# A change to a kernel

A Trainium2 kernel in Tile for eight cores. Each change is traced through the code before it is run; then its result is given, and at the end why.

## The inputs

From the reference program:

~~~python
D_MODEL = 1024
BATCH = 1
SEQ = 512
DEPTH = 2
CHUNK = 64
N_MIXERS = 4
N_A = len(range(0, DEPTH, N_MIXERS))
N_B = len(range(1, DEPTH, N_MIXERS))
N_C = len(range(2, DEPTH, N_MIXERS))
N_D = len(range(3, DEPTH, N_MIXERS))
EPS = 1e-6
Q_BLOCK = 128
MLA_HEADS = 16
MLA_NOPE = 64
MLA_ROPE = 32
MLA_QK = MLA_NOPE + MLA_ROPE
MLA_V = 64
MLA_Q_RANK = 384
MLA_KV_RANK = 256
ROPE_BASE = 10000.0
ML_HEADS = 4
ML_QK = D_MODEL // 8
ML_V = D_MODEL // 4
GATE_CAP = 15.0
GLA_HEADS = 4
GLA_K = D_MODEL // 8
GLA_V = D_MODEL // 4
GLA_GATE_RANK = 16
GLA_TAU = 16.0
CONV_WIDTH = 31
D_FF = 4 * D_MODEL
kernel_name = 'hybrid_streaming_encoder_block'
~~~

The reference program's inputs, by name, type and shape, before any split over the cores:

~~~text
x: bfloat16 [1, 512, 1024]
norm_mix: bfloat16 [2, 1024]
norm_ffn: bfloat16 [2, 1024]
mla_w_dq: bfloat16 [1, 1024, 384]
mla_q_norm: bfloat16 [1, 384]
mla_w_uq: bfloat16 [1, 384, 1536]
mla_w_dkv: bfloat16 [1, 1024, 288]
mla_kv_norm: bfloat16 [1, 256]
mla_w_ukv: bfloat16 [1, 256, 2048]
mla_q_gain: bfloat16 [1, 96]
mla_k_gain: bfloat16 [1, 96]
mla_w_o: bfloat16 [1, 1024, 1024]
mlstm_w_in: bfloat16 [1, 1024, 3072]
mlstm_w_if: bfloat16 [1, 1024, 8]
mlstm_b_if: bfloat16 [1, 8]
mlstm_head_norm: bfloat16 [1, 1024]
mlstm_w_o: bfloat16 [1, 1024, 1024]
gla_w_in: bfloat16 [0, 1024, 3072]
gla_w_a1: bfloat16 [0, 1024, 16]
gla_w_a2: bfloat16 [0, 16, 512]
gla_b_a: bfloat16 [0, 512]
gla_head_norm: bfloat16 [0, 1024]
gla_w_o: bfloat16 [0, 1024, 1024]
conv_w_pw1: bfloat16 [0, 1024, 2048]
conv_b_pw1: bfloat16 [0, 2048]
conv_w_dw: bfloat16 [0, 31, 1024]
conv_b_dw: bfloat16 [0, 1024]
conv_ln_g: bfloat16 [0, 1024]
conv_ln_b: bfloat16 [0, 1024]
conv_w_pw2: bfloat16 [0, 1024, 1024]
conv_b_pw2: bfloat16 [0, 1024]
ffn_w1: bfloat16 [2, 1024, 4096]
ffn_w2: bfloat16 [2, 4096, 1024]
~~~

## The kernel

This version passes the check below. Lines that stand in the diff are not repeated here, as marked.

~~~python
import numpy as np
import ml_dtypes
from concourse import mybir
import concourse.bass as bass
BF = mybir.dt.bfloat16
F16 = mybir.dt.float16
F32 = mybir.dt.float32
F32R = mybir.dt.float32r
ACT = mybir.ActivationFunctionType
ALU = mybir.AluOpType
AX = mybir.AxisListType
G8 = [list(range(8))]
ALL = ("core_a", "core_b", "hbm")
EPS = 1e-6
SYNC = mybir.DependencyInfo(mybir.DependencyClass.Sync, mybir.DependencyReason.DATA)
def input_shard_spec():
    return {
        "x": (None, ALL, None),
        "mla_w_uq": (None, None, ALL),
        "mla_w_ukv": (None, None, ALL),
        "ffn_w1": (None, None, ALL),
        "ffn_w2": (None, ALL, None),
    }
def _tables():
    half = 16
    inv = (10000.0 ** (-np.arange(half, dtype=np.float32) / np.float32(half))).astype(np.float32)
    ang = np.arange(512, dtype=np.float32)[:, None] * inv[None, :]
    cos, sin = np.cos(ang).T.astype(np.float32), np.sin(ang).T.astype(np.float32)
    cc = np.concatenate([cos, cos], 0)
    ss = np.concatenate([-sin, sin], 0)
# ... lines 31 to 41 stand in the diff
    c16[64:128, 0] = 1.0
    c16[0:64, 1, 0:64] = 1.0
    c16[64:128, 1, 64:128] = 1.0
    c16[64:96, 2] = 1.0
    pm = np.zeros((32, 160), np.float32)
    for c in range(96):
        pm[c % 32, c] = 1.0
    for c in range(64):
        pm[(c + 16) % 32, 96 + c] = 1.0
    return np.ascontiguousarray(qt), np.ascontiguousarray(kt), sel.astype(np.float16), tri, c16, pm
KEEP = ("x_sb", "wdq", "wdkv", "wuq", "wukv", "wq", "wkn", "wo0", "wo1", "w1_", "w2_", "win", "qtab", "qtg", "ones", "x1", "x2", "x3", "sm", "rows", "xT", "vt", "xof", "fo")
def kernel(tc, ins, outs):
    nc = tc.nc
    out = outs[0]
    qt_np, kt_np, sel_np, tri_np, c16_np, pm_np = _tables()
    qt_d = nc.inline_tensor(qt_np)
    kt_d = nc.inline_tensor(kt_np)
    sel_d = nc.inline_tensor(sel_np)
    f_d = nc.inline_tensor(np.concatenate([np.eye(128, dtype=np.float32), tri_np], 1))
    c16_d = nc.inline_tensor(c16_np)
    pm_d = nc.inline_tensor(pm_np)
    idb_d = nc.inline_tensor(np.eye(128).astype(ml_dtypes.bfloat16))
    with (
        tc.sbuf_pool(name="sb", bufs=1) as sb,
        tc.sbuf_pool(name="sc", bufs=1) as sc,
        tc.psum_pool(name="ps", bufs=7) as pp,
        tc.psum_pool(name="pw", bufs=1) as pw,
        tc.manual_schedule(engines={mybir.EngineType.PE}),
    ):
        def T(shape, dt, name):
            n = int(np.prod(shape[1:])) * (4 if dt in (F32, F32R) else 2)
            if name.startswith(KEEP) or n > 8192 or n <= 512:
                return sb.tile(shape, dt, name=name)
            if n > 2048:
                return sc.tile(shape, dt, name=name, tag="big", bufs=4)
            return sc.tile(shape, dt, name=name, tag="mid", bufs=20)
        def P(shape=(128, 512), dt=F32, name="b"):
            return pp.tile(list(shape), dt, name=name, tag="b")
        mm = nc.tensor.matmul
        V = nc.vector
        A = nc.scalar.activation
        def dma(o, i, after=None, eng=None):
            d = (eng or nc.sync).dma_start(out=o, in_=i)
            if after is not None:
                tc.add_manual_dep(d.ins, after.ins.name, SYNC, reason="load order")
            return d
        def kview(w):
            return w.rearrange("(k p) f -> p k f", p=128)
        x_sb = T([64, 1024], BF, "x_sb")
        dma(x_sb[:], ins["x"][0])
        gq = nc.gpsimd
        rowsA = T([16, 128], BF, "rowsA")
        dma(rowsA[:], ins["norm_mix"][:, :].rearrange("a (k f) -> (a k) f", f=128), eng=nc.scalar)
        idb = sb.tile([128, 128], BF, name="idb")
        dma(idb[:], idb_d[:, :])
        wdkv = T([128, 8, 288], BF, "wdkv")
        dma(wdkv[:], kview(ins["mla_w_dkv"][0]))
        wdq = T([128, 8, 384], BF, "wdq")
        dma(wdq[:], kview(ins["mla_w_dq"][0]))
        sm = T([1, 232], BF, "sm")
        dma(sm[:, 0:96], ins["mla_q_gain"][0:1, :], eng=gq)
        dma(sm[:, 112:208], ins["mla_k_gain"][0:1, :], eng=gq)
        rowsB = T([37, 128], BF, "rowsB")
        V.memset(rowsB[:], 0.0)
        dma(rowsB[32:35], ins["mla_q_norm"][0].rearrange("(k f) -> k f", f=128), eng=gq)
        dma(rowsB[35:37], ins["mla_kv_norm"][0].rearrange("(k f) -> k f", f=128), eng=gq)
        dma(rowsB[0:16], ins["norm_ffn"][:, :].rearrange("a (k f) -> (a k) f", f=128), eng=gq)
        dma(sm[:, 224:232], ins["mlstm_b_if"][0:1, :], eng=gq)
        pm = T([32, 160], F32, "pm")
        dma(pm[:], pm_d[:, :])
        pid = nc.sync.partition_id()
        head = nc.s_assert_within(pid >> 1, 0, 3, skip_runtime_bounds_check_because="the core index is below 8")
        ktab = T([64, 2, 64], F32, "ktab")
        dma(ktab[:], kt_d[bass.ds(pid, 1)].rearrange("o p c f -> (o p) c f"))
        sm2 = T([1, 128], BF, "sm2")
        dma(sm2[:], ins["mlstm_head_norm"][0:1, bass.ds(pid * 128, 128)])
        c16s = T([128, 3, 128], F16, "c16s")
        dma(c16s[:], c16_d[:, :, :])
        wukv = T([128, 2, 256], BF, "wukv")
        dma(wukv[:], kview(ins["mla_w_ukv"][0]))
        wuq = T([128, 3, 192], BF, "wuq")
        dma(wuq[:], kview(ins["mla_w_uq"][0]))
        qtab = T([128, 512], F32, "qtab")
# ... lines 125 to 139 stand in the diff
        wrm = sb.tile([128, 512], BF, name="wrm")
        V.memset(wrm[:], 0.0)
        eps = T([128, 1], F32, "eps")
# ... lines 143 to 148 stand in the diff
        V.memset(msk[0:1, 1, 0:64], -1e30)
        ones_f = sb.tile([128, 512], F32, name="ones_f")
        nc.gpsimd.memset(ones_f[:], 1.0)
        wps = pw.tile([128, 512], F32, name="wps")
        def warm(n):
            for _ in range(n):
                mm(wps[:], ones_b[:], wrm[:], start=True, stop=True)
        def gb(c, n=64):
            return c.unsqueeze(2).to_broadcast([128, c.shape[1], n])
        def bm(t, n):
            return t.unsqueeze(1).to_broadcast([t.shape[0], n, t.shape[1]])
        def rstd_from(ms, out_t, n, scale):
            A(out_t, ms, ACT.Ln, bias=eps[0:n], scale=scale)
            A(out_t, out_t, ACT.Exp, scale=-0.5)
        def coll(outs_, n=1):
            return tc.collective(replica_groups=G8, shared_outs=outs_, sems=n)
        def bc(cc, s, o, i, pat, gather):
# ... lines 166 to 188 stand in the diff
            nc.tensor.transpose(xtp[:, k, :], x_sb[:, k * 128:(k + 1) * 128], idb[0:64, 0:64])
        xT = T([128, 8, 64], F32, "xT")
        V.tensor_copy(xT[:], xtp[:])
        colp = P((128, 16), BF)
        nc.tensor.transpose(colp[:], rowsA[:], idb[0:16, 0:16])
# ... lines 194 to 207 stand in the diff
        wuv = wuq[:].rearrange("p k (h c) -> p k h c", h=2)
        wkvv = wukv[:].rearrange("p k (h c) -> p k h c", h=2)
        wkn = T([128, 2, 2, 64], BF, "wkn")
        warm(8)
        krp0 = P((32, 64))
        for k in range(8):
            mm(krp0[:], wdkv[:, k, 256:288], hn0[:, k, :], start=k == 0, stop=k == 7)
        krs0 = T([32, 64], F32, "krs0")
        V.tensor_copy(krs0[:], krp0[:])
        dn = P((128, 5, 64))
        for m in (3, 4, 0, 1, 2):
            for k in range(8):
                w = wdq[:, k, m * 128:(m + 1) * 128] if m < 3 else wdkv[:, k, (m - 3) * 128:(m - 2) * 128]
                mm(dn[:, m, :], w, hn0[:, k, :], start=k == 0, stop=k == 7)
            if m == 4:
                krp = P((96, 2, 64))
                mm(krp[:, 0, :], pm[:, 0:96], krs0[:], start=True, stop=True)
                mm(krp[0:64, 1, :], pm[:, 96:160], krs0[:], start=True, stop=True)
                for r, o, a, n in ((0, 0, 64, 32), (0, 32, 80, 32), (0, 64, 0, 64), (1, 0, 176, 32), (1, 32, 176, 32),
                                   (1, 64, 112, 64), (2, 0, 192, 32), (2, 32, 192, 32), (3, 0, 224, 8)):
                    mm(scp[o:o + n, r:r + 1], sm[:, a:a + n], ones_b[0:1, 0:1], start=True, stop=True, tile_position=(0, o))
                mm(scp[:, 4:5], sm2[:], ones_b[0:1, 0:1], start=True, stop=True)
                colq = P((128, 37), BF)
                nc.tensor.transpose(colq[:], rowsB[:], idb[0:37, 0:37])
                col = T([128, 37], F32, "col")
                V.tensor_copy(col[:], colq[:])
                g_ffn = [col[:, 0:8], col[:, 8:16]]
        V.tensor_copy(sc_[0:64, 0:3], scp[0:64, 0:3])
        V.tensor_copy(sc_[64:128, 0:2], scp[64:128, 0:2])
        V.tensor_copy(sc_[0:8, 3:4], scp[0:8, 3:4])
        V.tensor_copy(sc_[:, 4:5], scp[:, 4:5])
        qgk = T([128, 1], F32, "qgk")
        V.tensor_copy(qgk[0:64], sc_[0:64, 0:1])
        V.tensor_tensor(qgk[64:128], sc_[64:128, 0:1], sc_[64:128, 1:2], ALU.mult)
        ktg = T([64, 2, 64], F32, "ktg")
        V.tensor_scalar(ktg[:, 0], ktab[:, 0], sc_[0:64, 1:2], None, ALU.mult)
        V.tensor_scalar(ktg[:, 1], ktab[:, 1], sc_[0:64, 2:3], None, ALU.mult)
        pay = T([128, 6, 64], F16, "pay")
        V.memset(pay[96:128, 5, :], 0.0)
        k1 = T([64, 64], F32, "k1")
        k2 = T([64, 64], F32, "k2")
        V.tensor_tensor(k1[:], krp[0:64, 0], ktg[:, 0], ALU.mult)
        V.tensor_tensor(k2[:], krp[0:64, 1], ktg[:, 1], ALU.mult)
        V.tensor_tensor(pay[0:64, 5], k1[:], k2[:], ALU.add)
        A(pay[64:96, 5], krp[64:96, 0], ACT.Square, scale=0.125)
        GA = T([128, 6, 512], F16, "GA")
        GAv = GA[:].rearrange("p c (r f) -> p c r f", r=8)
        with coll([GA[:]]) as cc:
            dsq = T([128, 5, 64], BF, "dsq")
            A(dsq[:], dn[:], ACT.Square)
            dms = P((128, 2, 64))
            for m in range(2):
                mm(dms[:, 1, :], ones_b[:], dsq[:, 3 + m, :], start=m == 0, stop=m == 1)
            for m in range(3):
                mm(dms[:, 0, :], ones_b[:], dsq[:, m, :], start=m == 0, stop=m == 2)
            drs = T([128, 2, 64], F32, "drs")
            A(drs[:, 0], dms[:, 0], ACT.Ln, bias=eps[:], scale=1.0 / 384)
            A(drs[:, 1], dms[:, 1], ACT.Ln, bias=eps[:], scale=1.0 / 256)
            A(drs[:], drs[:], ACT.Exp, scale=-0.5)
            dng = T([128, 5, 64], F32, "dng")
            V.tensor_tensor(dng[:], dn[:], gb(col[:, 32:37]), ALU.mult)
            V.tensor_tensor(pay[:, 0:3], dng[:, 0:3], bm(drs[:, 0], 3), ALU.mult)
            V.tensor_tensor(pay[:, 3:5], dng[:, 3:5], bm(drs[:, 1], 2), ALU.mult)
            inc = bc(cc, 0, GAv, pay[:], "R p c f -> S p c R f", True)
            cc.wait_inc(cc.sems[0], inc, acquire=[GA[:]])
        for o, a, n in ((64, 0, 64), (0, 64, 32), (32, 80, 16), (48, 64, 16)):
            V.tensor_copy(wq[:, :, :, o:o + n], wuv[:, :, :, a:a + n])
        V.tensor_copy(wkn[:], wkvv[:, :, :, 0:64])
        qtg = T([128, 512], F32, "qtg")
        V.tensor_scalar(qtg[:], qtab[:], qgk[:], None, ALU.mult)
        vt = T([128, 4, 2, 128], F16, "vt")
        nc.gpsimd.memset(vt[:, :, 0, 64:128], 1.0)
        nc.gpsimd.memset(vt[:, :, 1, 0:64], 1.0)
        warm(12)
        knp = P()
# ... lines 283 to 315 stand in the diff
        A(krs[:], kln[:], ACT.Exp, scale=-0.5)
# ... lines 317 to 338 stand in the diff
            mm(st[:, j * 128:(j + 1) * 128], msk[:, 0, :], msk[:, 1, :], start=False, stop=False)
            for i in range(j, 4):
                mm(st[:, i * 128:(i + 1) * 128], nms[h][:, i:i + 1].to_broadcast([128, 128]), idb[:], start=False, stop=i == 3)
            pt = T([128, 512], BF, f"pt{h}{j}")
            A(pt[:, j * 128:512], st[:, j * 128:512], ACT.Exp)
            pts[h][j] = pt
        oT = T([128, 512], F16, "oT")
        ops = [None, None]
        def pv(h, js):
            if ops[h] is None:
# ... lines 349 to 447 stand in the diff
                if m not in ys:
                    ys[m] = P()
                for k in ks:
                    mm(ys[m][:], w2s[i][:, k, m * 128:(m + 1) * 128], us[:, k, :], start=k == 0, stop=k == 3)
                if 3 in ks:
                    if m % 2:
                        A(part[:, m, :], ys[m][:], ACT.Copy)
                    else:
                        V.tensor_copy(part[:, m, :], ys[m][:])
            def y_send(pc):
                inc = bc(cc, pc, recv[:, pc], part[:, 2 * pc:2 * pc + 2, :].rearrange("p m (s f) -> p m s f", s=8), "R p m S f -> S p R m f", False)
                cc.wait_inc(cc.sems[pc], inc, acquire=[recv[:, pc]])
            def y_piece(pc):
                y_mm(2 * pc, range(4))
                y_mm(2 * pc + 1, range(4))
                y_send(pc)
            def s_piece(pc):
                acc = P((128, 2, 64))
                for r in range(8):
                    mm(acc[:], idb[:], recv[:, pc, r], start=r == 0, stop=r == 7)
                done(pc, acc, cc)
            for m in range(3):
                y_mm(m, range(3))
            for m in range(2):
                y_mm(m, (3,))
            y_send(0)
            y_mm(2, (3,))
            y_mm(3, range(4))
            y_send(1)
            y_piece(2)
# ... lines 478 to 640 stand in the diff
        rstd_from(st_[:], st_[:], 128, 1.0 / 256)
        un = T([128, 8, 64], F16, "un")
# ... lines 643 to 651 stand in the diff
        pend = []
        def done1(pc, acc, cc):
            s = slice(2 * pc, 2 * pc + 2)
            tmp = T([128, 2, 64], F32, f"tmp{pc}")
            V.tensor_tensor(tmp[:], acc[:], bm(r2[:], 2), ALU.mult)
            V.tensor_tensor(xb[:, s], tmp[:], x3[:, s], ALU.add)
            if pc:
                f_send(pc - 1, cc)
            if pc == 3:
                f_send(3, cc)
        def f_send(pc, cc):
            fp = P((64, 2, 128), BF)
            for m in range(2):
                nc.tensor.transpose(fp[:, m, :], xb[:, 2 * pc + m, :], idb[:])
# ... lines 666 to 672 stand in the diff
~~~

## The check

Each version is built for the chip and then run in the instruction-level simulator with its race detector on. The run must end, and the outputs must be finite and agree with the reference within bounds. A version can fail by a data race, a semaphore race, a deadlock, NaN or inf, wrong values, a read of memory that it has not written, or a refusal by the build. The simulator fills memory that was never written with NaN and refuses most reads of bytes that still belong to an earlier tile. Tile gives a tile its slot at its first write; tiles of one tag take their slots in the order in which the code first writes them, while other ready work may be reordered; a deadlock over slots is found when the kernel is built. The race detector takes semaphore waits and drains, with what follows from them, as order. Queue order serves between TensorE's matmuls and transposes, except in the row-tile case below; on another engine it does not order a compute instruction's write after an earlier compute instruction's read, whatever the distance. It also counts as data races, when nothing orders them, two engines on one PSUM bank and 32-partition quadrant, reads included; two matmuls from different row tiles of one tiling mode into one bank and quadrant; and two Pool instructions in which different Q7 cores both read or both write the same 16 partitions, the cores being counted from each operand's start partition. A wait on an engine's compute instruction covers its earlier compute instructions. Most reads of SBUF or PSUM bytes last written under another tensor's name are refused, padding included.

## Change 1, to the kernel above

~~~diff
--- before.py
+++ after.py
@@ -31,11 +31,13 @@
     qt = np.concatenate([cc, ss, np.ones((64, 512), np.float32)], 0) * np.float32(96.0 ** -0.5)
     kt = np.stack([np.concatenate([cc, cc], 0), np.concatenate([ss, ss], 0)], 1)
     kt = kt.reshape(64, 2, 8, 64).transpose(2, 0, 1, 3)
-    sel = np.zeros((4, 64, 2, 128), np.float32)
+    sel = np.zeros((4, 64, 3, 128), np.float32)
     for h in range(4):
         for g in range(2):
             sel[h, 4 * g + h, g] = 1.0
             sel[h, 32 + 4 * g + h, g] = 1.0
+        sel[h, 0, 2] = 1.0
+        sel[h, 32, 2] = 1.0
     tri = np.where(np.arange(128)[None, :] < np.arange(128)[:, None], 1e30, 0.0).astype(np.float32)
     c16 = np.zeros((128, 3, 128), np.float16)
     c16[0:32, 0] = 1.0
@@ -125,15 +127,14 @@
         dma(qtab[:], qt_d[:, :])
         wo0 = T([128, 8, 1024], BF, "wo0")
         wo1 = T([128, 8, 1024], BF, "wo1")
-        w1s = [T([128, 8, 512], BF, f"w1_{i}") for i in range(2)]
+        w1s = [T([128, 8, 512], BF, "w1_")] * 2
         w2s = [T([128, 4, 1024], BF, f"w2_{i}") for i in range(2)]
         win = T([128, 4, 8, 128], BF, "win")
         wif = T([128, 8, 8], BF, "wif")
-        sel = T([64, 2, 128], F16, "sel")
+        sel = T([64, 3, 128], F16, "sel")
         fcon = T([128, 256], F32, "fcon")
         idf, tri = fcon[:, 0:128], fcon[:, 128:256]
         dma(wif[:], kview(ins["mlstm_w_if"][0]))
-        dma(w1s[0][:], kview(ins["ffn_w1"][0]))
         nc.scalar.preload_act_table_set("natural_log_exp_and_others")
         ones_b = sb.tile([128, 128], BF, name="ones_b")
         V.memset(ones_b[:], 1.0)
@@ -143,6 +144,10 @@
         V.memset(eps[:], EPS)
         one1 = T([128, 1], F32, "one1")
         V.memset(one1[:], 1.0)
+        ln256 = T([128, 1], F32, "ln256")
+        V.memset(ln256[:], float(np.log(256.0)))
+        m15 = T([128, 1], F32, "m15")
+        V.memset(m15[:], -15.0)
         msk = T([128, 2, 128], BF, "msk")
         V.memset(msk[:], 0.0)
         V.memset(msk[0:1, 0, 64:128], 1.0)
@@ -166,23 +171,29 @@
             kw = {"repeat": pat} if gather else {"rearrange": pat}
             return cc.remote_dma_broadcast_einops(o, i, remote_sem=cc.sems[s], **kw)
         class RowNorm:
-            def __init__(self, xf, g, tag):
-                self.xf, self.g, self.tag = xf, g, tag
+            def __init__(self, xf, tag):
+                self.xf, self.tag = xf, tag
                 self.sq = T([128, 8, 64], BF, "sq" + tag)
-                self.xg = T([128, 8, 64], F32, "xg" + tag)
                 self.ms = None
             def square(self, a, b):
                 A(self.sq[:, a:b], self.xf[:, a:b], ACT.Square)
-                V.tensor_tensor(self.xg[:, a:b], self.xf[:, a:b], gb(self.g[:, a:b]), ALU.mult)
             def sums(self, a, b):
                 if self.ms is None:
-                    self.ms = P((128, 64))
+                    self.bank = P()
+                    self.ms = self.bank[:, 0:64]
                 for k in range(a, b):
-                    mm(self.ms[:], ones_b[:], self.sq[:, k, :], start=k == 0, stop=k == 7)
-            def rstd(self):
-                rs = T([128, 64], F32, "rs" + self.tag)
-                rstd_from(self.ms[:], rs[:], 128, 1.0 / 1024)
-                return rs
+                    mm(self.ms, ones_b[:], self.sq[:, k, :], start=k == 0, stop=k == 7)
+            def logms(self):
+                lm = T([128, 64], F32, "lm" + self.tag)
+                A(lm[:], self.ms, ACT.Ln, bias=eps[:], scale=1.0 / 1024)
+                return lm
+        def scaled_gain(g, lm, tag):
+            c = T([128, 64], F32, "c" + tag)
+            nc.gpsimd.tensor_scalar(c[:], lm[:], 0.0, -0.5, ALU.max, ALU.mult)
+            A(c[:], c[:], ACT.Exp)
+            gc = T([128, 8, 64], F32, "gc" + tag)
+            nc.gpsimd.tensor_tensor(gc[:], gb(g), bm(c[:], 8), ALU.mult)
+            return gc
         warm(6)
         xtp = P((128, 8, 64), BF)
         for k in range(8):
@@ -194,14 +205,19 @@
         colA = T([128, 16], F32, "colA")
         V.tensor_copy(colA[:], colp[:])
         g_mix = [colA[:, 0:8], colA[:, 8:16]]
-        rn = RowNorm(xT, g_mix[0], "0")
+        rn = RowNorm(xT, "0")
         rn.square(0, 8)
+        xg0 = T([128, 8, 64], F32, "xg0")
+        V.tensor_tensor(xg0[:], xT[:], gb(g_mix[0]), ALU.mult)
         rn.sums(0, 8)
-        rs0 = rn.rstd()
+        lm0 = rn.logms()
+        rs0 = T([128, 64], F32, "rs0")
+        A(rs0[:], lm0[:], ACT.Exp, scale=-0.5)
         hn0 = T([128, 8, 64], F16, "hn0")
-        V.tensor_tensor(hn0[:], rn.xg[:], bm(rs0[:], 8), ALU.mult)
-        V.tensor_copy(sm[:, 96:112], sm[:, 64:80])
-        V.tensor_copy(sm[:, 208:224], sm[:, 176:192])
+        i_hn = V.tensor_tensor(hn0[:], xg0[:], bm(rs0[:], 8), ALU.mult)
+        for o, a in ((96, 64), (208, 176)):
+            d = V.tensor_copy(sm[:, o:o + 16], sm[:, a:a + 16])
+            tc.add_manual_dep(d.ins, i_hn.ins.name, SYNC, reason="order")
         scp = P((128, 5))
         sc_ = T([128, 5], F32, "sc_")
         wq = T([128, 3, 2, 128], BF, "wq")
@@ -283,33 +299,24 @@
         for k in range(2):
             i_kn = mm(knp[:], wkn[:, k].rearrange("p h c -> p (h c)"), GA[:, 3 + k, :], start=k == 0, stop=k == 1)
         dma(wo0[:], kview(ins["mla_w_o"][0]), after=i_kn)
-        dma(w2s[0][:], kview(ins["ffn_w2"][0]), after=i_kn)
+        dma(w1s[0][:], kview(ins["ffn_w1"][0]), after=i_kn)
         ksq = T([128, 512], F16, "ksq")
         A(ksq[:], knp[:], ACT.Square, scale=0.125)
-        qps, qns, qTs = [], [], []
-        def qproj(h):
+        qns, qsqs, qTs = [], [], []
+        for h in range(2):
             qp = P()
             for k in range(3):
                 mm(qp[:], wq[:, k, h, :], GA[:, k, :], start=k == 0, stop=k == 2)
-            qps.append(qp)
             qsq = T([128, 512], F16, f"qsq{h}")
             A(qsq[:], qp[:], ACT.Square, scale=0.125)
-            qn = T([128, 512], F32, f"qn{h}")
+            qsqs.append(qsq)
+            qn = T([128, 512], F32R, f"qn{h}")
             V.tensor_tensor(qn[:], qp[:], qtg[:], ALU.mult)
             qns.append(qn)
-            return qsq
-        def qnorm(h, qsq):
-            qms = P()
-            mm(qms[:], c16s[:, 0, :], qsq[:], start=True, stop=True)
-            qrs = T([128, 512], F32, f"qrs{h}")
-            rstd_from(qms[:], qrs[:], 128, 64.0 / 96)
-            qT = T([128, 512], F32R, f"qT{h}")
-            qTs.append(qT)
-            return lambda: V.tensor_tensor(qT[:], qns[h][:], qrs[:], ALU.mult)
-        qsq0 = qproj(0)
-        kms = P()
-        mm(kms[:], c16s[:, 2, :], GA[:, 5, :], start=True, stop=False)
-        mm(kms[:], c16s[:, 1, :], ksq[:], start=False, stop=True)
+            if h == 0:
+                kms = P()
+                mm(kms[:], c16s[:, 2, :], GA[:, 5, :], start=True, stop=False)
+                mm(kms[:], c16s[:, 1, :], ksq[:], start=False, stop=True)
         kln = T([128, 512], F32, "kln")
         A(kln[:], kms[:], ACT.Ln, bias=eps[:], scale=64.0 / 96)
         krs = T([128, 512], F32, "krs")
@@ -317,22 +324,41 @@
         kTs = [T([128, 512], F32R, f"kT{h}") for h in range(2)]
         V.tensor_tensor(kTs[0][64:128], knp[0:64], krs[0:64], ALU.mult)
         V.tensor_tensor(kTs[0][0:64], GA[0:64, 5, :], krs[0:64], ALU.mult)
-        q0 = qnorm(0, qsq0)
-        q0()
-        qsq1 = qproj(1)
         krx = T([64, 512], F32, "krx")
-        A(krx[:], kln[64:128], ACT.Exp, scale=-0.5)
+        nc.gpsimd.tensor_copy(krx[:], krs[64:128])
+        nc.gpsimd.tensor_tensor(kTs[1][0:64], GA[0:64, 5, :], krx[:], ALU.mult)
+        qms = P()
+        mm(qms[:], c16s[:, 0, :], qsqs[0][:], start=True, stop=True)
+        qcp = P((128, 8))
+        for h in range(2):
+            for i in range(4):
+                mm(qcp[:, 4 * h + i:4 * h + i + 1], qsqs[h][:, i * 128:(i + 1) * 128], c16s[:, 0, 0:1], start=True, stop=True)
+        vp = P((128, 4, 128))
+        for b in range(4):
+            for k in range(2):
+                mm(vp[:, b, :], GA[:, 3 + k, b * 128:(b + 1) * 128], wkvv[:, k, :, 64:128], start=k == 0, stop=k == 1)
+        qrs = [T([128, 512], F32, f"qrs{h}") for h in range(2)]
+        qrc = T([128, 8], F32, "qrc")
+        A(qrs[0][:], qms[:], ACT.Ln, bias=eps[:], scale=64.0 / 96)
+        A(qrc[:], qcp[:], ACT.Ln, bias=eps[:], scale=64.0 / 96)
+        A(qrs[0][:], qrs[0][:], ACT.Exp, scale=-0.5)
+        A(qrc[:], qrc[:], ACT.Exp, scale=-0.5)
         V.tensor_tensor(kTs[1][64:128], knp[64:128], krs[64:128], ALU.mult)
-        nc.gpsimd.tensor_tensor(kTs[1][0:64], GA[0:64, 5, :], krx[:], ALU.mult)
-        q1 = qnorm(1, qsq1)
+        nmr = [T([128, 4], F32, f"nmr{h}") for h in range(2)]
         nms = [T([128, 4], BF, f"nm{h}") for h in range(2)]
         pts = [[None] * 4, [None] * 4]
-        def s_max(h, i):
-            s = P()
-            n = (i + 1) * 128
-            mm(s[:, 0:n], qTs[h][:, i * 128:n], kTs[h][:, 0:n], start=True, stop=False)
-            mm(s[:, i * 128:n], msk[:, 1, :], msk[:, 0, :], start=False, stop=True)
-            V.tensor_reduce(nms[h][:, i:i + 1], s[:, 0:n], AX.X, ALU.max, negate=True)
+        def s_max(h):
+            for i in range(4):
+                s = P()
+                n = (i + 1) * 128
+                mm(s[:, 0:n], qns[h][:, i * 128:n], kTs[h][:, 0:n], start=True, stop=False)
+                mm(s[:, i * 128:n], msk[:, 1, :], msk[:, 0, :], start=False, stop=True)
+                V.tensor_reduce(nmr[h][:, i:i + 1], s[:, 0:n], AX.X, ALU.max, negate=True)
+            V.tensor_tensor(nms[h][:], nmr[h][:], qrc[:, 4 * h:4 * h + 4], ALU.mult)
+        def q_norm(h):
+            qT = T([128, 512], F32R, f"qT{h}")
+            qTs.append(qT)
+            V.tensor_tensor(qT[:], qns[h][:], qrs[h][:], ALU.mult)
         def s_exp(h, j):
             st = P()
             mm(st[:, j * 128:512], kTs[h][:, j * 128:(j + 1) * 128], qTs[h][:, j * 128:512], start=True, stop=False)
@@ -349,99 +375,91 @@
                 ops[h] = P()
             for j in js:
                 mm(ops[h][:, j * 128:512], vt[:, j, h, :], pts[h][j][:, j * 128:512], start=j == 0, stop=j == 3)
-        def o_out(h):
+        def o_out(h, a, b):
             op = ops[h]
             so, sd = slice(64 * h, 64 * h + 64), slice(64 - 64 * h, 128 - 64 * h)
-            rc = T([128, 512], F32, f"rc{h}")
-            A(rc[so], op[sd], ACT.Ln)
-            A(rc[so], rc[so], ACT.Exp, scale=-1.0)
-            V.tensor_tensor(oT[so], op[so], rc[so], ALU.mult)
-        for i in (3, 2, 1, 0):
-            s_max(0, i)
-        q1()
-        vp = P((128, 4, 128))
-        for b in range(4):
-            for k in range(2):
-                mm(vp[:, b, :], GA[:, 3 + k, b * 128:(b + 1) * 128], wkvv[:, k, :, 64:128], start=k == 0, stop=k == 1)
+            rc = T([128, 512], F32, f"rc{h}{a}")
+            A(rc[so, a:b], op[sd, a:b], ACT.Ln)
+            A(rc[so, a:b], rc[so, a:b], ACT.Exp, scale=-1.0)
+            V.tensor_tensor(oT[so, a:b], op[so, a:b], rc[so, a:b], ALU.mult)
+        q_norm(0)
+        s_max(0)
+        qms1 = P()
+        mm(qms1[:], c16s[:, 0, :], qsqs[1][:], start=True, stop=True)
+        A(qrs[1][:], qms1[:], ACT.Ln, bias=eps[:], scale=64.0 / 96)
+        A(qrs[1][:], qrs[1][:], ACT.Exp, scale=-0.5)
         A(vt[:, :, 0, 0:64], vp[:, :, 0:64], ACT.Copy)
         A(vt[:, :, 1, 64:128], vp[:, :, 64:128], ACT.Copy)
         s_exp(0, 0)
         s_exp(0, 1)
-        s_max(1, 3)
-        s_max(1, 2)
+        s_max(1)
+        q_norm(1)
         s_exp(0, 2)
-        s_max(1, 1)
         s_exp(0, 3)
-        s_max(1, 0)
         pv(0, (0, 1, 2, 3))
         s_exp(1, 0)
         s_exp(1, 1)
-        o_out(0)
-        s_exp(1, 2)
-        s_exp(1, 3)
+        o_out(0, 0, 512)
         oG = T([128, 8, 64], F16, "oG")
         with coll([oG[:]]) as cc:
-            pv(1, (0, 1, 2, 3))
-            o_out(1)
+            pv(1, (0, 1))
+            s_exp(1, 2)
+            s_exp(1, 3)
+            o_out(1, 0, 256)
+            pv(1, (2, 3))
+            o_out(1, 256, 512)
             inc = bc(cc, 0, oG[:], oT[:].rearrange("p (s f) -> p s f", s=8), "R p S f -> S p R f", False)
             cc.wait_inc(cc.sems[0], inc, acquire=[oG[:]])
         warm(12)
-        def out_proj(wo, rhs, xres, tag, norm):
-            y = P((128, 8, 64))
-            xn = T([128, 8, 64], F32, "x" + tag)
-            norm.xf = xn
-            last = None
-            for half in range(2):
-                a, b = 4 * half, 4 * half + 4
-                for m in range(a, b):
-                    for k in range(8):
-                        last = mm(y[:, m, :], wo[:, k, m * 128:(m + 1) * 128], rhs[:, k, :], start=k == 0, stop=k == 7)
-                V.tensor_tensor(xn[:, a:b], y[:, a:b], xres[:, a:b], ALU.add)
-                norm.square(a, b)
-                if half:
-                    norm.sums(0, 4)
-            warm(2)
-            norm.sums(4, 8)
-            return xn, last
-        def ffn_in(i, xres, wo, rhs, dt):
+        def ffn_in(i, xres, wo, rhs, dt, gc):
             tag = f"f{i}"
             hG = T([128, 8, 512], dt, "hG" + tag)
             hGv = hG[:].rearrange("p c (r f) -> p c r f", r=8)
             hn = T([128, 8, 64], dt, "hn" + tag)
-            norm = RowNorm(None, g_ffn[i], tag)
-            with coll([hG[:]], 2) as cc:
-                xn, last = out_proj(wo, rhs, xres, f"{2 * i + 1}", norm)
-                rs = norm.rstd()
-                for p in range(2):
-                    s = slice(4 * p, 4 * p + 4)
-                    if i == 0:
-                        V.tensor_tensor(hn[:, s], norm.xg[:, s], bm(rs[:], 4), ALU.mult)
-                    else:
-                        V.tensor_copy(hn[:, s], norm.xg[:, s])
-                    inc = bc(cc, p, hGv[:, s], hn[:, s], "R p c f -> S p c R f", True)
-                for p in range(2):
-                    cc.wait_inc(cc.sems[p], inc, acquire=[hG[:, 4 * p:4 * p + 4]])
-            return xn, rs, hG
-        def ffn(i, hG, dt, done):
+            xn = T([128, 8, 64], F32, f"x{2 * i + 1}")
+            norm = RowNorm(xn, tag)
+            ya = [P((128, 4, 64)) for _ in range(2)]
+            with coll([hG[:]], 4) as cc:
+                for pc in range(4):
+                    s = slice(2 * pc, 2 * pc + 2)
+                    y = ya[pc % 2]
+                    yo = 2 * (pc // 2)
+                    for m in (0, 1):
+                        for k in range(8):
+                            mm(y[:, yo + m, :], wo[:, k, (2 * pc + m) * 128:(2 * pc + m + 1) * 128], rhs[:, k, :], start=k == 0, stop=k == 7)
+                    V.tensor_tensor(xn[:, s], y[:, yo:yo + 2], xres[:, s], ALU.add)
+                    V.tensor_tensor(hn[:, s], xn[:, s], gc[:, s], ALU.mult)
+                    inc = bc(cc, pc, hGv[:, s], hn[:, s], "R p c f -> S p c R f", True)
+                    norm.square(2 * pc, 2 * pc + 2)
+                for pc in range(4):
+                    cc.wait_inc(cc.sems[pc], inc, acquire=[hG[:, 2 * pc:2 * pc + 2]])
+                norm.sums(0, 8)
+            return xn, norm.logms(), hG
+        def ffn(i, hG, dt, done, between):
             tag = f"f{i}"
-            warm(10)
+            warm(2)
             us = T([128, 4, 512], dt, "u" + tag)
             hs = [P() for _ in range(4)]
             for m in range(4):
-                for k in range(4):
+                for k in range(2):
                     last = mm(hs[m][:], w1s[i][:, k, m * 128:(m + 1) * 128], hG[:, k, :], start=k == 0, stop=False)
-            if i == 0:
-                later_loads(last)
+                if m == 0:
+                    dma(w2s[i][:], kview(ins["ffn_w2"][i]), after=last)
+                    if i == 0:
+                        later_loads(last)
+            for m in range(4):
+                for k in range(2, 4):
+                    mm(hs[m][:], w1s[i][:, k, m * 128:(m + 1) * 128], hG[:, k, :], start=False, stop=False)
             for m in range(4):
                 for k in range(4, 8):
                     mm(hs[m][:], w1s[i][:, k, m * 128:(m + 1) * 128], hG[:, k, :], start=False, stop=k == 7)
                 r = T([128, 512], F32, f"r{tag}{m}")
                 V.tensor_scalar(r[:], hs[m][:], 0.0, None, ALU.max)
-                A(us[:, m, :], r[:], ACT.Square)
+                A(us[:, m, :], r[:], ACT.Square, scale=0.0625)
             part = T([128, 8, 512], BF, "part" + tag)
             recv = T([128, 4, 8, 2, 64], BF, "recv" + tag)
             accs = {}
-            ctx = coll([recv[:]] if i == 0 else [recv[:], fG[:]], 4 if i == 0 else 8)
+            ctx = coll([recv[:], mG[:], gG[:]] if i == 0 else [recv[:], fG[:]], 9 if i == 0 else 8)
             cc = ctx.__enter__()
             ys = {}
             def y_mm(m, ks):
@@ -478,163 +496,178 @@
             s_piece(0)
             y_piece(3)
             s_piece(1)
-            warm(2)
             s_piece(2)
-            warm(5)
+            between()
             s_piece(3)
-            return ctx
+            return ctx, cc
         def later_loads(last):
             wi = ins["mlstm_w_in"][0]
             for j, off in enumerate((head * 128, head * 128 + 512, pid * 128 + 1024, pid * 128 + 2048)):
                 dma(win[:, j], kview(wi[:, bass.ds(off, 128)]), after=last if j == 0 else None)
             dma(sel[:], sel_d[bass.ds(head, 1)].rearrange("o p c f -> (o p) c f"))
             dma(fcon[:], f_d[:, :])
-            dma(w1s[1][:], kview(ins["ffn_w1"][1]))
-        x1, rs1, hG0 = ffn_in(0, xT, wo0, oG, F16)
+        gc0 = scaled_gain(g_ffn[0], lm0, "0")
+        x1, lm1, hG0 = ffn_in(0, xT, wo0, oG, F16, gc0)
+        r1 = T([128, 64], F32, "r1")
+        V.scalar_tensor_tensor(r1[:], lm0[:], 0.0, lm1[:], ALU.max, ALU.subtract)
+        A(r1[:], r1[:], ACT.Exp, bias=ln256[:])
+        gc1 = scaled_gain(g_mix[1], lm1, "1")
         x2 = T([128, 8, 64], F32, "x2")
-        mnorm = RowNorm(x2, g_mix[1], "m")
+        mnorm = RowNorm(x2, "m")
+        mG = T([128, 8, 512], F16, "mG")
+        mGv = mG[:].rearrange("p c (r f) -> p c r f", r=8)
+        gG = T([64, 3, 8, 64], F16, "gG")
+        hn1 = T([128, 8, 64], F16, "hn1")
         def done0(pc, acc, cc):
             s = slice(2 * pc, 2 * pc + 2)
-            V.tensor_tensor(x2[:, s], acc[:], x1[:, s], ALU.add)
+            tmp = T([128, 2, 64], F32, f"tma{pc}")
+            V.tensor_tensor(tmp[:], acc[:], bm(r1[:], 2), ALU.mult)
+            V.tensor_tensor(x2[:, s], tmp[:], x1[:, s], ALU.add)
+            V.tensor_tensor(hn1[:, s], x2[:, s], gc1[:, s], ALU.mult)
+            inc = bc(cc, 4 + pc, mGv[:, s], hn1[:, s], "R p c f -> S p c R f", True)
+            cc.wait_inc(cc.sems[4 + pc], inc, acquire=[mG[:, s]])
             mnorm.square(2 * pc, 2 * pc + 2)
-            if pc >= 2:
-                mnorm.sums(2 * pc - 4, 2 * pc - 2)
-        ctx = ffn(0, hG0, F16, done0)
-        ctx.__exit__(None, None, None)
-        mG = T([128, 8, 512], F16, "mG")
-        mGv = mG[:].rearrange("p c (r f) -> p c r f", r=8)
-        gG = T([64, 8, 2, 64], F16, "gG")
-        hn1 = T([128, 8, 64], F16, "hn1")
-        with coll([mG[:], gG[:]], 3) as cc:
-            mnorm.sums(4, 6)
-            warm(2)
-            mnorm.sums(6, 8)
-            rsm = mnorm.rstd()
-            for p in range(2):
-                s = slice(4 * p, 4 * p + 4)
-                V.tensor_tensor(hn1[:, s], mnorm.xg[:, s], bm(rsm[:], 4), ALU.mult)
-                inc = bc(cc, p, mGv[:, s], hn1[:, s], "R p c f -> S p c R f", True)
-            warm(3)
-            gp = P((8, 64))
-            for k in range(8):
-                mm(gp[:], wif[:, k, :], hn1[:, k, :], start=k == 0, stop=k == 7)
-            b2 = T([8, 1], F32, "b2")
-            V.tensor_scalar(b2[:], sc_[0:8, 3:4], 2.0 / 15, None, ALU.mult)
-            ge = T([8, 64], F32, "ge")
-            A(ge[:], gp[:], ACT.Exp, bias=b2[:], scale=2.0 / 15)
-            V.tensor_scalar(ge[:], ge[:], 1.0, None, ALU.add)
-            gr = T([8, 64], F32, "gr")
-            V.reciprocal(gr[:], ge[:])
-            gv = T([8, 2, 64], F32, "gv")
-            V.tensor_scalar(gv[:, 0], gr[:], -30.0, 15.0, ALU.mult, ALU.add)
-            A(gv[:, 1], gv[:, 0], ACT.Exp, scale=-1.0)
-            A(gv[:, 1], gv[:, 1], ACT.Ln, bias=one1[0:8])
-            gpay = T([64, 2, 64], F16, "gpay")
-            nc.gpsimd.memset(gpay[:], 0.0)
-            V.tensor_copy(gpay[0:8], gv[:])
-            V.tensor_tensor(gpay[32:40], gv[:], gpay[0:8], ALU.subtract)
-            inc2 = bc(cc, 2, gG[:].rearrange("p r c f -> p r (c f)"), gpay[:].rearrange("p c f -> p (c f)"), "R p f -> S p R f", True)
-            for p in range(2):
-                cc.wait_inc(cc.sems[p], inc, acquire=[mG[:, 4 * p:4 * p + 4]])
-            cc.wait_inc(cc.sems[2], inc2, acquire=[gG[:]])
-        warm(8)
         prj = {}
         def proj(j, ks):
+            if j not in prj:
+                prj[j] = P()
             for k in ks:
                 r = mm(prj[j][:], win[:, j, k, :], mG[:, k, :], start=k == 0, stop=k == 7)
             return r
-        prj = {0: P(), 1: P()}
-        proj(0, range(4))
-        i_pj = proj(1, range(4))
+        def between0():
+            for j in (0, 1):
+                proj(j, range(4))
+        ctx, cc = ffn(0, hG0, F16, done0, between0)
+        for j in (0, 1):
+            proj(j, range(4, 6))
+        mnorm.sums(0, 8)
+        gp = mnorm.bank[0:8, 64:128]
+        for k in range(8):
+            mm(gp, wif[:, k, :], hn1[:, k, :], start=k == 0, stop=k == 7)
+        lm2 = mnorm.logms()
+        gv = T([8, 3, 64], F32, "gv")
+        V.scalar_tensor_tensor(gv[:, 2], lm1[0:8], 0.0, lm2[0:8], ALU.max, ALU.subtract)
+        fr = T([8, 64], F32, "fr")
+        A(fr[:], gv[:, 2], ACT.Exp, scale=0.5)
+        gz = T([8, 64], F32, "gz")
+        V.tensor_tensor(gz[:], gp, fr[:], ALU.mult)
+        b2 = T([8, 1], F32, "b2")
+        V.tensor_scalar(b2[:], sc_[0:8, 3:4], 2.0 / 15, None, ALU.mult)
+        ge = T([8, 64], F32, "ge")
+        A(ge[:], gz[:], ACT.Exp, bias=b2[:], scale=2.0 / 15)
+        V.tensor_scalar(ge[:], ge[:], 1e18, 1.0, ALU.min, ALU.add)
+        gr = T([8, 64], F32, "gr")
+        V.reciprocal(gr[:], ge[:])
+        A(gv[:, 1], gr[:], ACT.Exp, bias=m15[0:8], scale=30.0)
+        A(gv[:, 1], gv[:, 1], ACT.Ln, bias=one1[0:8])
+        V.tensor_scalar(gv[:, 0], gr[:], -30.0, 15.0, ALU.mult, ALU.add)
+        gpay = T([64, 3, 64], F16, "gpay")
+        nc.gpsimd.memset(gpay[:], 0.0)
+        V.tensor_copy(gpay[0:8], gv[:])
+        V.tensor_tensor(gpay[32:40], gv[:], gpay[0:8], ALU.subtract)
+        inc = bc(cc, 8, gG[:], gpay[:], "R p c f -> S p c R f", True)
+        cc.wait_inc(cc.sems[8], inc, acquire=[gG[:]])
+        ctx.__exit__(None, None, None)
+        for j in (0, 1):
+            i_pj = proj(j, range(6, 8))
         dma(wo1[:], kview(ins["mlstm_w_o"][0]), after=i_pj)
-        dma(w2s[1][:], kview(ins["ffn_w2"][1]), after=i_pj)
-        gip, gfp = P(), P()
-        mm(gfp[:], sel[:, 1, :], gG[:, :, 1, :], start=True, stop=True)
-        mm(gip[:], sel[:, 0, :], gG[:, :, 0, :], start=True, stop=True)
-        proj(0, range(4, 8))
-        proj(1, range(4, 8))
+        dma(w1s[1][:], kview(ins["ffn_w1"][1]), after=i_pj)
+        qk = []
+        for j in range(2):
+            t = T([128, 512], F16, f"qk{j}")
+            A(t[:], prj[j][:], ACT.Copy)
+            qk.append(t)
+        proj(3, range(8))
+        osb = T([128, 512], F32, "osb")
+        A(osb[:], prj[3][:], ACT.Copy)
+        mvp = P((128, 4, 128))
+        for b in range(4):
+            for k in range(8):
+                mm(mvp[:, b, :], mG[:, k, b * 128:(b + 1) * 128], win[:, 2, k, :], start=k == 0, stop=k == 7)
+        gfp, gip, glp = P(), P(), P()
+        mm(gfp[:], sel[:, 1, :], gG[:, 1, :, :], start=True, stop=True)
+        mm(gip[:], sel[:, 0, :], gG[:, 0, :, :], start=True, stop=True)
+        mm(glp[:], sel[:, 2, :], gG[:, 2, :, :], start=True, stop=True)
+        lcp = mnorm.bank[:, 128:132]
+        for b in range(4):
+            mm(lcp[:, b:b + 1], gG[:, 2, 2 * b:2 * b + 2, :], sel[:, 2, 0:1], start=True, stop=True)
+        lc = T([128, 4], F32, "lc")
+        A(lc[:], lcp, ACT.Copy, scale=0.5)
+        fc = T([128, 4], F32, "fc")
+        A(fc[:], lc[:], ACT.Exp)
+        ft = T([128, 512], F32, "ft")
+        A(ft[:], glp[:], ACT.Exp, scale=0.5)
+        of = T([128, 512], F32, "of")
+        nc.gpsimd.tensor_tensor(of[:], osb[:], ft[:], ALU.mult)
+        mv = T([128, 4, 128], F16, "mv")
+        for b in range(4):
+            A(mv[:, b], mvp[:, b], ACT.Copy, scale=fc[:, b:b + 1])
         bn = T([128, 512], F32, "bn")
         V.tensor_tensor_scan(bn[:], ones_f[:], gfp[:], 0.0, ALU.mult, ALU.add)
         av = T([128, 512], F32, "av")
         V.tensor_tensor(av[:], gip[:], bn[:], ALU.add)
         mx = T([128, 512], F32, "mx")
         V.tensor_tensor_scan(mx[:], av[:], av[:], 0.0, ALU.max, ALU.max)
-        as_ = T([128, 4], F32, "as_")
-        junk = T([128, 128], F32, "junk")
-        qk = []
-        for j in range(2):
-            t = T([128, 512], F16, f"qk{j}")
-            A(t[:], prj[j][:], ACT.Copy)
-            qk.append(t)
         ss = []
         for b in range(4):
             s = P()
             mm(s[:, b * 128:512], qk[1][:, b * 128:(b + 1) * 128], qk[0][:, b * 128:512], start=True, stop=True)
             ss.append(s)
-        prj[3] = P()
-        proj(3, range(8))
+        as_ = T([128, 4], F32, "as_")
+        junk = T([128, 128], F32, "junk")
         mxd = T([128, 4, 128], F32, "mxd")
-        V.tensor_tensor(mxd[:], mx[:].rearrange("p (j f) -> p j f", j=4), bm(tri, 4), ALU.add)
         es = []
         for j in range(4):
-            V.scalar_tensor_tensor(junk[:], av[:, j * 128:(j + 1) * 128], 1.0, idf, ALU.mult, ALU.mult, accum_out=as_[:, j:j + 1])
+            V.scalar_tensor_tensor(junk[:], av[:, j * 128:(j + 1) * 128], lc[:, j:j + 1], idf, ALU.add, ALU.mult, accum_out=as_[:, j:j + 1])
+            if j == 0:
+                V.tensor_tensor(mxd[:], mx[:].rearrange("p (j f) -> p j f", j=4), bm(tri, 4), ALU.add)
             e = T([128, 512], F32, f"e{j}")
             A(e[:, j * 128:(j + 1) * 128], mxd[:, j, :], ACT.Exp, bias=as_[:, j:j + 1], scale=-1.0)
             if j < 3:
                 A(e[:, (j + 1) * 128:512], mx[:, (j + 1) * 128:512], ACT.Exp, bias=as_[:, j:j + 1], scale=-1.0)
             es.append(e)
         emt = T([128, 512], F32, "emt")
-        nc.gpsimd.tensor_tensor(emt[:], bn[:], mx[:], ALU.subtract)
+        V.scalar_tensor_tensor(emt[:], glp[:], -0.5, bn[:], ALU.mult, ALU.add)
+        nc.gpsimd.tensor_tensor(emt[:], emt[:], mx[:], ALU.subtract)
         A(emt[:], emt[:], ACT.Exp)
         pjs = []
         for j in range(4):
             pj = T([128, 512], BF, f"pj{j}")
             V.scalar_tensor_tensor(pj[:, j * 128:512], ss[j][:, j * 128:512], 128.0 ** -0.5, es[j][:, j * 128:512], ALU.mult, ALU.mult)
             pjs.append(pj)
-        mvp = P((128, 4, 128))
-        mv = T([128, 4, 128], F16, "mv")
-        def vproj(b):
-            for k in range(8):
-                mm(mvp[:, b, :], mG[:, k, b * 128:(b + 1) * 128], win[:, 2, k, :], start=k == 0, stop=k == 7)
-        vproj(0)
-        vproj(1)
-        nump, denp = P(), P()
+        denp, nump = P(), P()
         for j in range(4):
             sl = slice(j * 128, 512)
             mm(denp[:, sl], ones_b[:], pjs[j][:, sl], start=j == 0, stop=j == 3)
-        dm = T([128, 512], F32, "dm")
-        A(dm[:], denp[:], ACT.Abs)
-        V.tensor_tensor(dm[:], dm[:], emt[:], ALU.max)
-        vproj(2)
-        vproj(3)
-        A(mv[:], mvp[:], ACT.Copy)
-        A(dm[:], dm[:], ACT.Ln)
-        A(dm[:], dm[:], ACT.Exp, scale=-1.0)
         for j in range(4):
             sl = slice(j * 128, 512)
             mm(nump[:, sl], mv[:, j, :], pjs[j][:, sl], start=j == 0, stop=j == 3)
         oe = T([128, 512], F32, "oe")
-        A(oe[:], prj[3][:], ACT.Exp, scale=-1.0)
-        V.tensor_scalar(oe[:], oe[:], 1e18, None, ALU.min)
+        A(oe[:], of[:], ACT.Exp, scale=-1.0)
+        nc.gpsimd.tensor_scalar(oe[:], oe[:], 1e18, None, ALU.min)
         A(oe[:], oe[:], ACT.Ln, bias=one1[:])
+        dm = T([128, 512], F32, "dm")
+        A(dm[:], denp[:], ACT.Abs)
+        V.tensor_tensor(dm[:], dm[:], emt[:], ALU.max)
         A(oe[:], oe[:], ACT.Exp, scale=-1.0)
+        A(dm[:], dm[:], ACT.Ln)
+        hsq = T([128, 512], BF, "hsq")
+        A(hsq[:], nump[:], ACT.Square)
+        A(dm[:], dm[:], ACT.Exp, scale=-1.0)
         doe = T([128, 512], F32, "doe")
         V.scalar_tensor_tensor(doe[:], oe[:], sc_[:, 4:5], dm[:], ALU.mult, ALU.mult)
         dm2 = T([128, 512], F32, "dm2")
         nc.gpsimd.tensor_tensor(dm2[:], dm[:], dm[:], ALU.mult)
-        hsq = T([128, 512], BF, "hsq")
-        A(hsq[:], nump[:], ACT.Square)
         up = T([128, 2, 512], BF, "up")
         ur = T([128, 8, 2, 64], BF, "ur")
         with coll([ur[:]]) as cc:
-            warm(2)
             hms = P()
             mm(hms[:], ones_b[:], hsq[:], start=True, stop=True)
             V.tensor_tensor(up[:, 0], nump[:], doe[:], ALU.mult)
             V.tensor_tensor(up[:, 1], hms[:], dm2[:], ALU.mult)
             inc = bc(cc, 0, ur[:], up[:].rearrange("p c (s f) -> p c s f", s=8), "R p c S f -> S p R c f", False)
             cc.wait_inc(cc.sems[0], inc, acquire=[ur[:]])
-        warm(10)
+        warm(8)
         st_ = T([128, 4, 64], F32, "st_")
         urv = ur[:].rearrange("p (h two) c f -> p h two c f", two=2)
         V.tensor_tensor(st_[:], urv[:, :, 0, 1, :], urv[:, :, 1, 1, :], ALU.add)
@@ -643,9 +676,11 @@
         unv = un[:].rearrange("p (h two) f -> p h two f", two=2)
         for w in range(2):
             V.tensor_tensor(unv[:, :, w, :], urv[:, :, w, 0, :], st_[:], ALU.mult)
-        x3, rs3, hG1 = ffn_in(1, x2, wo1, un, BF)
+        gc2 = T([128, 8, 64], F32, "gc2")
+        nc.gpsimd.tensor_copy(gc2[:], gb(g_ffn[1]))
+        x3, lm3, hG1 = ffn_in(1, x2, wo1, un, BF, gc2)
         r2 = T([128, 64], F32, "r2")
-        V.tensor_tensor(r2[:], rs3[:], rs3[:], ALU.mult)
+        A(r2[:], lm3[:], ACT.Exp, bias=ln256[:], scale=-1.0)
         fG = T([64, 4, 8, 256], BF, "fG")
         fo = T([64, 4, 256], BF, "fo")
         xb = T([128, 8, 64], BF, "xb")
@@ -666,7 +701,7 @@
             V.tensor_copy(fo[:, pc], fp[:].rearrange("p k f -> p (k f)"))
             inc = bc(cc, 4 + pc, fG[:, pc], fo[:, pc], "R p f -> S p R f", True)
             cc.wait_inc(cc.sems[4 + pc], inc, acquire=[fG[:, pc]])
-        ctx = ffn(1, hG1, BF, done1)
+        ctx, _ = ffn(1, hG1, BF, done1, lambda: warm(3))
         ctx.__exit__(None, None, None)
         for pc in range(4):
             dma(out[0, :, pc * 256:(pc + 1) * 256].rearrange("(r p) f -> p r f", p=64), fG[:, pc])
~~~

### Trace

1. The hunks, in order.
- `sel` grows to `[64, 3, 128]` (512 to 768 bytes), so it moves from `sb` to tag `mid`.
- `w1s` becomes one tile used twice; its first load moves behind `i_kn`.
- `ln256` and `m15` are added.
- `RowNorm` loses its gain and owns a whole PSUM bank. `scaled_gain` runs on Pool, but for its Exp on ACT.
- Attention: `qn` becomes F32R, maxima come from the unnormalised q, `qcp` holds column sums, `krx` is copied by Pool, and `o_out` takes column ranges.
- `ffn_in` sends four pieces with 4 semaphores, using two banks `ya`.
- `ffn(0)` opens one collective over `recv`, `mG`, `gG` with 9 semaphores. `done0` sends `mG` pieces, and the gate is sent inside the same context.
- `gG` is `[64, 3, 8, 64]`, 3072 bytes, so it moves from `mid` to `big`.
- mLSTM: `glp`, `lcp`, `fc` and `ft` apply the norm factor late.

2. Norm algebra. In ffn 0, `hn = xn*g*exp(-0.5*max(lm0,0))`. The true factor is `exp(-0.5*lm1)`, so the squared activation needs `exp(max(lm0,0)-lm1)`. `r1` is that with bias `ln256`, and `scale=0.0625` inside the Square gives 1/256, so the product is exact. In ffn 1, `gc2` is the bare gain and `r2 = 256*exp(-lm3)`. Both agree.

3. mLSTM algebra. `gv[:,2] = max(lm1,0)-lm2`, so the missing factor is f = exp(0.5*gv). Gates: `gz = gp*fr`. Output gate: `of = osb*ft`. Values: `fc` per key row. Keys: `as_` adds `lc`, which is log f. The query factor is missing from `nump` and `denp`, but `emt` is divided by it through `-0.5*glp`, so the ratio is unchanged. `hsq` and `dm2` carry the same omission and cancel. Rows 0 and 32 of `sel[:, 2]` pick value plus F16 residual, and all eight gate rows hold the same log. Values agree.

4. Attention. `nmr` is the negated maximum over unnormalised q, and `nms = nmr*qrc`. `qrc` is positive and equals the same `exp(-0.5*ln(...))` for 128 queries per column, so the maximum scales correctly. For h=1, `qrc[:, 4:8]` matches `qcp[:, 4*h+i]`. `tensor_reduce` reads PSUM and writes SBUF, which VectorE may do.

5. `o_out(1, 0, 256)` after `pv(1, (0, 1))`. Do later j touch columns 0:256? j=2 starts at 256, so the sums are final. The bank's group is still open (stop only at j=3). The Trainium skill's PSUM page states that a synchronised read of a partial sum mid-group is allowed. The reads share a bank with later matmuls, and dependencies are tracked per bank, so PE j=2 waits for them.

6. `ya` banks. pc=2 writes columns 2:4 of the bank that pc=0 filled. Its `start=True` clears bits over the bank but leaves the data, and pc=0's groups are complete. The Vector read of pc=0 and PE's pc=2 write are serialised by the bank rule. The same holds for `mnorm.bank`: sums, then `gp` at 64:128, then `lcp` at 128:132, each group finished before the next opens.

7. PSUM slots, 7 of them. At the mLSTM: bank, prj0, prj1, prj3, mvp, gfp, gip make 7. `glp` is the eighth, and prj0 is freed by the `qk0` copy, which needs nothing later on PE. The four `s` banks then take prj1, prj3 and whatever lc, bn, av or mv releases; none waits on a later matmul. In attention, knp, qp0, kms, qp1, qms, qcp, vp make 7; the first `s` takes qp0's bank once `qsq0` and `qn0` are done. No cycle appears.

8. Tag `mid`, 20 slots. Attention peak: c16s, ksq, qsq0, qsq1, qn0, qn1, kln, krs, kT0, kT1, krx, qrs0, qrs1, qT0, pt00, pt01, qT1 make 17, and ksq, kln, krs, krx and qrs0 release before later pts. mLSTM: sel, fcon, qk0, qk1, osb, ft, of, mv, bn, av, mx, mxd, e0 to e3, emt make 17; qk, osb, ft and sel release before the last pj. Both fit.

9. Tag `big`, 4 slots: GA, hGf0, uf0, partf0, recvf0, mG, gG. By first data write: GA, hG, us, part fill it; recv takes GA's slot, mG takes hG's (its matmuls precede), and gG takes us's, free after `y_piece(3)`. That order closes. But if opening the collective itself fixed slots for `recv`, `mG`, `gG`, then us, recv, mG, gG would hold all four, `part` would wait for us, and us would wait for `y_mm` behind `s_piece(0)`, which needs `part` sent: a build deadlock. Where the collective claims a destination is not printed. The stated rule is slot at first write, and the first writes of `mG` and `gG` are the sends in `done0` and after `gpay`. This stays a real risk.

10. Remote ordering. `between0` reads `mG[:, 0:4]`, pieces 0 and 1, each covered by `cc.wait_inc(cc.sems[4 + pc], ...)`. Every peer sends them in its own `s_piece(0)` and `s_piece(1)`, before it blocks in `between0`. Piece 2 is read by `range(4, 6)`, and piece 3 by `range(6, 8)` after the exit. `gG` uses `sems[8]`, the ninth. Each semaphore has one broadcast, so no wait can be met by another piece.

11. Pool cores. `nc.gpsimd.tensor_copy(krx[:], krs[64:128])` lets cores 0 to 3 read partitions 64 to 127, which `scaled_gain`'s full-width read gives to cores 4 to 7. Are they ordered? The next Pool instruction reads `krx`, and the Trainium skill's GPSIMD page says such a read is ordered by a wait on the producer's semaphore; Tile generates waits for read-after-write. If the `c` operation runs earlier, ACT's `A(c[:], c[:], ACT.Exp)` waits for it, and once ACT runs that before `krs` the chain reaches the copy. Whether an opening remains if the scheduler places it otherwise is not shown here.

12. `w1_` reload: the second DMA overwrites bytes read by ffn 0's matmuls, in the same tile, so write-after-read is tracked. `w2s[0]` loads after the first `hs` pair, ahead of `y_mm`.

13. Weighing. Algebra, PSUM and semaphores close. The riskiest new access is the remote write into `gG` in the full `big` tag, closed by first-write order after `us` is released; next is the Pool copy of step 11. The forecast is a pass, with a slot deadlock as the main alternative.

Verdict before the run: it passes the check (chance of passing: 60 in 100).

### Result

The version deadlocked.

~~~text
concourse.bass_interp.DeadlockException: Deadlock detected!
Tile partf0_757 (needed by I-774, InstTensorCopy from kernel.py::474) is waiting for a slot of tag 'big' of pool 'sc' (bufs=4); all of that tag's slots are held by gG_697, mG_696, recvf0_758, uf0_701.
If the tiles on a line above must be live at the same time, raise bufs= for their tag or give some of them another tag.
Core 0, ins I-777, InstRemoteDMABroadcastHostgenTriggerAnt from kernel.py::172 deadlocked waiting for instruction I-776, InstActivation from kernel.py::472 to complete in instruction I-777
Core 0, ins I-777, InstRemoteDMABroadcastHostgenTriggerAnt from kernel.py::172 deadlocked waiting for instruction I-774, InstTensorCopy from kernel.py::474 to complete in instruction I-777
Core 0, ins I-778, InstRemoteWaitInc from kernel.py::477 deadlocked waiting for instruction I-777, InstRemoteDMABroadcastHostgenTriggerAnt from kernel.py::172 to complete in instruction I-778
Core 0, ins I-787, InstRemoteDMABroadcastHostgenTriggerAnt from kernel.py::172 deadlocked waiting for instruction I-780, InstTensorCopy from kernel.py::474 to complete in instruction I-787
Core 0, ins I-787, InstRemoteDMABroadcastHostgenTriggerAnt from kernel.py::172 deadlocked waiting for instruction I-786, InstActivation from kernel.py::472 to complete in instruction I-787
Core 0, ins I-787, InstRemoteDMABroadcastHostgenTriggerAnt from kernel.py::172 deadlocked waiting for instruction I-778, InstRemoteWaitInc from kernel.py::477 to start in instruction I-787
Core 0, ins I-788, InstRemoteWaitInc from kernel.py::477 deadlocked waiting for instruction I-787, InstRemoteDMABroadcastHostgenTriggerAnt from kernel.py::172 to complete in instruction I-788
Core 0, ins I-801, InstRemoteDMABroadcastHostgenTriggerAnt from kernel.py::172 deadlocked waiting for instruction I-800, InstActivat
~~~

## Trying a fix

Step 9 found this in its alternative order: opening the collective of ffn 0 claims recvf0_758, mG_696 and gG_697 beside uf0_701, filling the 4 slots of big before partf0_757 is written by I-774. Five tiles overlap, so gG needs its own 3072 bytes through KEEP.

~~~diff
--- before.py
+++ after.py
@@ -52,5 +52,5 @@
         pm[(c + 16) % 32, 96 + c] = 1.0
     return np.ascontiguousarray(qt), np.ascontiguousarray(kt), sel.astype(np.float16), tri, c16, pm
-KEEP = ("x_sb", "wdq", "wdkv", "wuq", "wukv", "wq", "wkn", "wo0", "wo1", "w1_", "w2_", "win", "qtab", "qtg", "ones", "x1", "x2", "x3", "sm", "rows", "xT", "vt", "xof", "fo")
+KEEP = ("x_sb", "wdq", "wdkv", "wuq", "wukv", "wq", "wkn", "wo0", "wo1", "w1_", "w2_", "win", "qtab", "qtg", "ones", "x1", "x2", "x3", "sm", "rows", "xT", "vt", "xof", "fo", "gG")
 def kernel(tc, ins, outs):
     nc = tc.nc
~~~

Then uf0, recvf0, mG and partf0 are exactly four in big, with GA and hGf0 released by reads already behind them. The extra 3072 bytes in sb fit in the 8192 that the shared w1_ tile freed, less about 5 KiB of small new tiles. Faults that the deadlock hid remain possible: the Pool copy into krx of step 11, the mid slots, or a race on the nine semaphores. Chance of passing: 66 in 100.

The patched version stopped with an error in the simulator.

~~~text
concourse.bass_interp.WorkerFailure: Worker process crashed during simulation: 1 (exit code 1), 2 (exit code 1), 3 (exit code 1), 4 (exit code 1), 5 (exit code 1), 6 (exit code 1), 7 (exit code 1), 8 (exit code 1)
Worker 1 raised RuntimeError: Attempt to read from psum tensor b_538 but that data is in the middle of an accumulation group.
(The other workers' errors are in this exception's `raised`, and on stderr.)
~~~

### A second try, on top of the first

The slot deadlock is gone; a fault that it hid now shows. Tensor b_538 is a PSUM bank of tag b, read before its stop. The message names no line, but the likely one is ops[1], the only printed bank so read: pv(1, (0, 1)) issues j=0 with start and j=1 without stop, then o_out(1, 0, 256) reads it, and stop comes only at j=3. The change moved that read forward. Columns 0:256 are final then, and hardware allows such a read, but the simulator refuses it. The repair here closes these columns as their own group. Splitting by columns in one bank keeps the early send and the 7 slots: 0:256 takes j=0,1 with stop; 256:512 takes j=0 to 3 after that read.

~~~diff
--- before.py
+++ after.py
@@ -371,9 +371,10 @@
         oT = T([128, 512], F16, "oT")
         ops = [None, None]
-        def pv(h, js):
+        def pv(h, js, a=0, b=512):
             if ops[h] is None:
                 ops[h] = P()
             for j in js:
-                mm(ops[h][:, j * 128:512], vt[:, j, h, :], pts[h][j][:, j * 128:512], start=j == 0, stop=j == 3)
+                c = max(a, j * 128)
+                mm(ops[h][:, c:b], vt[:, j, h, :], pts[h][j][:, c:b], start=j == 0, stop=j == js[-1])
         def o_out(h, a, b):
             op = ops[h]
@@ -403,9 +404,9 @@
         oG = T([128, 8, 64], F16, "oG")
         with coll([oG[:]]) as cc:
-            pv(1, (0, 1))
+            pv(1, (0, 1), 0, 256)
             s_exp(1, 2)
             s_exp(1, 3)
             o_out(1, 0, 256)
-            pv(1, (2, 3))
+            pv(1, (0, 1, 2, 3), 256, 512)
             o_out(1, 256, 512)
             inc = bc(cc, 0, oG[:], oT[:].rearrange("p (s f) -> p s f", s=8), "R p S f -> S p R f", False)
~~~

Each half of ops[1] is now read only after its own stop. The second start clears written-bits, not the finished data, and bank dependencies make it wait for the reads of o_out(1, 0, 256), as with ya. Two matmuls are added and no bank; pt10 and pt11 live slightly longer in mid, which has room. Later code has not yet run, so the Pool copy into krx, a race or wrong values may still appear. Chance of passing: 68 in 100.

The patched version passed the check.

The pass confirms that moving only `gG` lets the four slots serve `uf0`, `recvf0`, `mG` and `partf0`, and bears out `ops[1]` as `b_538`. The first try removes the deadlock; the second meets the simulator's rule on open groups, where hardware allows the read. Neither was run on a chip. It gives up starting j=0 and j=1 on columns 256:512 before the read in `o_out(1, 0, 256)`. "keeps the early send" is wrong: one `bc` sends `oT` after both `o_out` calls; the early part is the normalisation.

## Why change 1 failed

A destination listed in `shared_outs` holds its slot from the opening of the collective. The run shows this: the sends into `mG` and `gG` come only after `recv` has been read, so none could have been issued while `part` waited. Before the change, `mG` and `gG` belonged to a separate collective opened after `ctx.__exit__`, and `gG`, at 2048 bytes, was in tag `mid`.

The second rule is the simulator's: it refuses to read the columns of a PSUM tensor that an open accumulation group has written, even ones that no later matmul touches. The stop of j=3 covers only 384:512, yet it opened the whole bank to reading in the kernel before the change, where `o_out` came after it. Hardware allows a synchronised read of a partial sum, as step 5 says, so that refusal shows no wrong value on a chip.

The trace in hindsight. Step 9 found the cycle, naming the four holders and the waiting `part`, then set it aside, and step 13 called it "closed by first-write order". The first-write rule does not say that opening a collective is no claim. `coll([recv[:], mG[:], gG[:]])` names local buffers that peers push into, and it opens before `part` is written. The order in step 9, with `part` ahead of `recv`, is therefore false.

Step 5 saw that the group was still open and that columns 0:256 were final, but it took permission on hardware for permission in the check, so step 13's "PSUM" among the things that close is false for the check. The deadlock hid this until the first try.

Step 11's possible Pool overlap on `krx` did not surface: the patched version leaves that copy alone, and the check reported no race over it.

To carry over. When a change lists more tiles in one collective's `shared_outs`, count them all as holding their tag's slots from the opening of the collective, together with tiles still live, before allowing a slot for a source tile first written inside it. Recheck which tag a tile falls into when its shape grows. For this check, when a read of PSUM moves ahead of the last matmul of its group, give the columns it reads a group that stops before it.
